# A change to a kernel

A Trainium2 kernel in raw Bass. Each change is traced through the code before it is run; then its result is given, and at the end why.

## The inputs

From the reference program:

~~~python
D_MODEL = 1024
BATCH = 1
SEQ = 256
DEPTH = 1
D_RNN = 1024
RNN_BLOCKS = 8
RNN_BLOCK_W = D_RNN // RNN_BLOCKS
CONV_W = 4
LRU_C = 8.0
N_HEADS = 8
HEAD_DIM = 128
D_ATTN = N_HEADS * HEAD_DIM
ROT_DIM = HEAD_DIM // 4
ROPE_THETA = 500000.0
DILATED_GROUPS = ((128, 1), (512, 4), (2048, 16))
NEG_INF = -1e30
IN_WIDTHS = (D_RNN, D_RNN, D_ATTN, D_ATTN, D_ATTN, D_ATTN, D_MODEL, D_MODEL)
D_IN = sum(IN_WIDTHS)
IN_SPLITS = [int(s) for s in np.cumsum(IN_WIDTHS)[:-1]]
NORM_EPS = 1e-6
DEPTH_2 = 2
PLE_DIM = 256
D_FF = 2816
EPS = 1e-6
ROPE_THETA_2 = 10000.0
RET_THETA = 10000.0
N_NORMS = 7
A_HEADS = 4
A_DK = 128
A_DV = 128
A_CHUNK = 64
B_Q_HEADS = 8
B_KV_HEADS = 2
B_HEAD_DIM = 64
B_WINDOW = 128
B_BLOCK = 128
C_HEADS = 4
C_DK = 256
C_DV = 512
C_CHUNK = 128
N_EVEN = (DEPTH_2 + 1) // 2
N_ODD = DEPTH_2 // 2
A_KW = A_HEADS * A_DK
A_VW = A_HEADS * A_DV
B_QW = B_Q_HEADS * B_HEAD_DIM
B_KW = B_KV_HEADS * B_HEAD_DIM
EVEN_IN = 2 * A_KW + 2 * A_VW + B_QW + 2 * B_KW
def setup_inputs(seed=0):
    out = dict(first_inputs(seed))
    for name, value in second_inputs(seed + 1).items():
        if name != "x":
            out[name + "_2"] = value
    return out
def setup_inputs(seed=0):
    import zlib
    import numpy as np
    out = dict(_drawn_inputs(seed))
    spreads = {}
    factors = {'g_norm': 8.0,
     'b_mod': 4.484,
     'b_gate': 27.388,
     'conv_b': 7.419,
     'b_a': 63.762,
     'b_x': 50.495,
     'hgrn_lb_2': 6.031}
    for name, (base, spread) in spreads.items():
        noise = np.random.default_rng([zlib.crc32(name.encode()), seed]).standard_normal(out[name].shape)
        drawn = base * np.exp(spread * noise) if base else spread * noise
        out[name] = __import__('jax').numpy.asarray(drawn.astype(out[name].dtype))
    for name, factor in factors.items():
        out[name] = (out[name] * factor).astype(out[name].dtype)
    return out
~~~

## The kernel

This version passes the check below. Parts that the changes do not touch are left out, as marked.

~~~python
import math
from contextlib import ExitStack
import numpy as np
import concourse.bass as bass
from concourse import mybir
from concourse.alu_op_type import AluOpType as ALU
F32 = mybir.dt.float32
F32R = mybir.dt.float32r
I32 = mybir.dt.int32
ACT = mybir.ActivationFunctionType
AX_X = mybir.AxisListType.X
P = 128
SEQ, D = 256, 1024
TOK = SEQ // P
KC = D // P
UNIT = 2048
RING = 4
BANK = 512
# ... lines 19 to 32 left out
C_HEADS, C_DK, C_DV = 4, 256, 512
FREQ1, FREQB, FREQC = ROT1 // 2, B_HD // 2, C_DK // 2
FREQS = FREQ1 + FREQB + FREQC
ROPE1 = slice(0, FREQ1)
ROPEB = slice(FREQ1, FREQ1 + FREQB)
ROPEC = slice(FREQ1 + FREQB, FREQS)
# ... lines 39 to 59 left out
FIRST_ORDER = ((0, 0), (0, 1), (1, 0), (1, 1), (2, 0), (3, 0), (2, 1), (3, 1))
MOD_PE = ((0, 2), (0,))
MOD_DVE = ((1, 3, 4, 5, 6, 7), (1, 2, 3, 4, 5, 6, 7))
EVEN_TURNS = ("q0 k0 q1 k1 f0 g0 p0 p4 p1 p5 f1 g1 p2 p6 p3 p7 s0 s1 h0 h1").split()
SWA_SCORES = (11, 13, 15, 17)
# ... lines 65 to 71 stand in the diff
ATT_SPLITS = {25: (0, 1), 28: (2, 3)}
COL, _at = {}, 0
for _name, _n in (("c", 8), ("g_norm", 8), ("b_mod", 16), ("conv_w", 32), ("conv_b", 8), ("b_a", 8),
                  ("b_x", 8), ("lam", 8), ("lb", 8)):
    COL[_name] = _at
# ... lines 77 to 79 left out
def build(nc, io):
    with ExitStack() as ctx:
        def sem(name):
            return ctx.enter_context(nc.semaphore(name))
# ... lines 84 to 96 left out
        xn = sb("xn", [P, TOK, D])
        feeds = sb("feeds", [P, 2, KC, SEQ], F32R)
        feed_hi, feed_lo = feeds[:, 0, :, :], feeds[:, 1, :, :]
# ... lines 100 to 105 left out
        c_act = sb("c_act", [P, KC])
        mod = sb("mod", [P, 16])
        scale_g = sb("scale_g", [P, KC])
        sp8 = sb("sp8", [P, KC])
        nsp8 = sb("nsp8", [P, KC])
# ... lines 111 to 131 left out
        tiny = sb("tiny", [P, 10, KC])
# ... lines 133 to 230 left out
        qcT = sb("qcT", [P, KC, SEQ])
        kcT = sb("kcT", [P, KC, SEQ])
        feed2_hi = placed("feed2_hi", [P, KC, SEQ], F32R, pool_at)
        feed2_lo = placed("feed2_lo", [P, KC, SEQ], F32R, pool_at + 4 * KC * SEQ)
        junk_c = placed("junk_c", [P, TOK, D], F32, base[0])
        vc_hi = sb("vc_hi", [P, TOK, C_HEADS, C_DV], F32R)
        sgc = sb("sgc", [P, TOK, C_HEADS, C_DV])
# ... lines 238 to 245 left out
        turn = ctx.enter_context(nc.psum_tensor("turn", [P, 2, BANK], F32))
# ... lines 247 to 271 left out
        moved = [sem(f"moved{i}") for i in range(2)]
# ... lines 273 to 291 left out
        scores_ready, scores_read = sem("scores_ready"), sem("scores_read")
        probs_ready, probs_turned, probs_moved = sem("probs_ready"), sem("probs_turned"), sem("probs_moved")
        mixed, mixed_read = sem("mixed"), sem("mixed_read")
        gate_zeroed, gate_bias = sem("gate_zeroed"), sem("gate_bias")
        gateb_ready, gateb_moved = sem("gateb_ready"), sem("gateb_moved")
        silu_done = sem("silu_done")
# ... lines 298 to 303 stand in the diff
        ea_ready, ebd_in, keys_ready = sem("ea_ready"), sem("ebd_in"), sem("keys_ready")
        sink_in, sink_exp = sem("sink_in"), sem("sink_exp")
        even_consts, swa_scored, swa_max, swa_p = sem("even_consts"), sem("swa_scored"), sem("swa_max"), sem("swa_p")
        swa_mixed, pt_ready, q_silu, hgrn_out = sem("swa_mixed"), sem("pt_ready"), sem("q_silu"), sem("hgrn_out")
        sq_ready, sqm_ready, rstdm_ready, silu_ready, gated = (
            sem("sq_ready"), sem("sqm_ready"), sem("rstdm_ready"), sem("silu_ready"), sem("gated"))
# ... lines 310 to 313 left out
        def lanes(t):
            return slice(P * t, P * t + P)
        def wait_rest(engine, u, it=None):
            engine.wait_ge(lo_ready, u + 1 if it is None else it * RING + (u + 1))
        def mod_source(half, r):
            pair, part = r // 2, slice(D * (r % 2), D * (r % 2) + D)
            if half == 0:
                return mod_raw[:, pair, part]
            return mod_raw[:, RING + 2 + pair, part] if pair < 2 else mod_more[:, pair - 2, part]
        def by_kind(ap, half):
            return ap.rearrange("p (s f) -> p s f", s=2)[:, :, 4 * half:4 * half + 4]
        def mod_count(half, r):
            return half * len(MOD_DVE[0]) + MOD_DVE[half].index(r) + 1
# ... lines 327 to 332 stand in the diff
            return [ap[:, P * i:P * i + P] for i in range(n)]
        gates_at = []
        block = ctx.enter_context(nc.Block())
        @block.scalar
        def _(act):
            n = {"u": 0, "e": [0, 0], "first": 0, "used": 0, "tb": 0, "ss": 0, "h": 0, "ple": 0, "mix": 0, "pre": 0,
                 "scaled": 0, "made": 0}
            def hi(times=1, it=None):
                for _ in range(times):
# ... lines 342 to 345 left out
                    more = 0 if it is None else it
# ... lines 347 to 352 left out
                    act.activation(whi[:, u % RING, :], raw[:, u % RING, :], ACT.Copy).then_inc(hi_ready, 1)
            def sums(t, units=RING, it=None):
                n["e"][t] += 1
                if t == 0:
                    n["first"] += 1
                    act.wait_ge(first_sums, n["first"] if it is None else it + n["first"])
                else:
                    n["used"] += units
                    act.wait_ge(unit_used, n["used"] if it is None else it * RING + n["used"])
# ... lines 362 to 364 left out
            def square_sum(src, junk):
                i = n["ss"] % 4
                n["ss"] += 1
                act.activation(junk, src, ACT.Square, accum_out=ss[:, i:i + 1]).then_inc(ss_ready, 1)
# ... lines 369 to 373 left out
            def next_turn(it=None):
                b, k = n["tb"] % 2, n["tb"] // 2
                n["tb"] += 1
                act.wait_ge(turned[b], (0 if it is None else it) + (k + 1))
                return b
            def feed(dst, t, parts=2):
                for i in range(parts):
                    b = next_turn()
                    act.activation(dst[:, 4 * i:4 * i + 4, lanes(t)],
                                   turn[:, b, :].rearrange("p (c s) -> p c s", c=4), ACT.Copy).then_inc(fed_hi, 1)
# ... lines 384 to 386 left out
            def load_gains(dst, src, signal):
                act.dma_start(dst[:, :], src.partition_broadcast(P)).then_inc(signal, 16)
            def first_rows():
                act.wait_ge(rstd_ready, 1)
                act.activation(xn[:, 0, :], h[:, 0, :], ACT.Copy, scale=rs[:, 0:1]).then_inc(x_staged[0], 1)
            def first_feed(half, t):
                b = next_turn()
                act.wait_ge(mod_done, half + 1)
                for c in range(4):
                    f = 4 * half + c
                    act.activation(full[:, f, lanes(t)], turn[:, b, P * c:P * c + P], ACT.Identity,
                                   bias=mod[:, f:f + 1], scale=scale_g[:, f:f + 1])\
                        .then_inc(moved[b] if c == 3 else first_full, 1)
                act.wait_ge(first_full, 3 * (2 * half + t + 1))
                act.wait_ge(moved[b], half + 1)
                part = (slice(None), slice(4 * half, 4 * half + 4), lanes(t))
                act.activation(feed_hi[part], full[part], ACT.Copy).then_inc(fed_hi, 1)
            act.wait_ge(setup_loaded, 16)
            act.activation(c_act[:, :], cols[:, COL["c"]:COL["c"] + KC], ACT.Silu).then_inc(c_ready, 1)
# ... lines 406 to 417 left out
            def block1_sums(g, t):
                if g in (G_Q, G_K):
                    sums(t)
                    act.activation(xn[:, t, :], acc[t][:, :], ACT.Copy).then_inc(acc_free[t], 1)
                elif g == G_V:
                    sums(t)
                    act.activation(v1[:, t, :], acc[t][:, :], ACT.Copy).then_inc(acc_free[t], 1)
                elif g == G_XZ0:
                    sums(t)
                    act.activation(xn[:, t, 0:BANK], acc[t][:, 0:BANK], ACT.Copy).then_inc(staged_act, 1)
# ... lines 428 to 436 left out
                elif g == G_OA:
                    sums(t)
                    act.wait_ge(rnn_out, 2)
                    act.activation(feed_hi[:, :, lanes(t)], sz[:, :, lanes(t)], ACT.Copy).then_inc(rnn_fed_hi, 1)
# ... lines 441 to 472 left out
            def block1_turned(g, t):
                if g in (G_Q, G_K):
# ... lines 475 to 477 left out
                    act.activation(dst[:, 4:8, lanes(t)], turn[:, b, :].rearrange("p (c s) -> p c s", c=4),
                                   ACT.Copy).then_inc(moved[b], 1)
                elif g == G_XZ0:
                    b = next_turn()
                    act.activation(xr[:, :, CONV_W - 1 + P * t:CONV_W - 1 + P * t + P],
                                   turn[:, b, :].rearrange("p (c s) -> p c s", c=4), ACT.Copy).then_inc(moved[b], 1)
                    n["tb"] += 1
                    if t == TOK - 1:
                        act.wait_ge(moved[b], n["tb"] // 2)
# ... lines 487 to 490 left out
            def gates(half, which):
                for pair in range(2):
# ... lines 493 to 501 left out
                    last.then_inc(moved[b], 1)
                if which == 1:
                    for b in range(2):
                        act.wait_ge(moved[b], n["tb"] // 2)
# ... lines 506 to 588 left out
            def embed(layer):
                act.wait_ge(ple_loaded, 16 * (layer + 1))
                act.activation(pT_hi[layer][:, :, :], pT[layer][:, :, :], ACT.Copy).then_inc(ple_hi, 1)
            def ffn(second, layer):
# ... lines 593 to 596 left out
                def hidden(t):
                    b = next_turn()
                    act.activation(hid_hi[:, 0:4, lanes(t)], turn[:, b, :].rearrange("p (c s) -> p c s", c=4),
                                   ACT.Copy).then_inc(fed_hi, 1)
                def tile_gate(it=None):
                    n["scaled"] += 1
                    act.wait_ge(gate_scaled, n["scaled"] if it is None else it * 2 + n["scaled"])
                    act.activation(sgl[:, :, 0, :], sgl[:, :, 0, :], ACT.Silu).then_inc(silu_done, 1)
                def tile_rest(c, it=None):
                    n["e"][c] += 1
                    if c == 0:
                        n["first"] += 1
                        act.wait_ge(first_sums, n["first"] if it is None else it * 2 + n["first"])
                    else:
                        n["used"] += 2
                        act.wait_ge(unit_used, n["used"] if it is None else it * RING + n["used"])
                    both = acc[c][:, :].rearrange("p (i x n) -> p i x n", i=2, x=2)
                    act.activation(sgl[:, c, :, :], both[:, :, 1, :], ACT.Copy).then_inc(rest_copied, 1)
                def tile_hi(j, it=None):
                    n["made"] += 1
                    act.wait_ge(hid_made, n["made"] if it is None else it * 2 + n["made"])
                    at = slice(2 * j, 2 * j + 2) if it is None else bass.ds(it * 4 + 2 * j, 2)
                    act.activation(hid_hi[:, at, :], hid[:, :, 0, :], ACT.Copy).then_inc(fed_hi, 1)
# ... lines 620 to 753 left out
            def even():
                act.wait_ge(even_loaded, 16 * 5)
                act.activation(bias_r[:, :], bias_b[:, :], ACT.Copy).then_inc(even_consts, 1)
                act.activation(ident_r[:, :], ident[:, :], ACT.Copy).then_inc(even_consts, 1)
                turns0 = n["tb"] + 2
                def arrived(name):
                    use = turns0 + EVEN_TURNS.index(name)
                    act.wait_ge(turned[use % 2], use // 2 + 1)
                    return use % 2
                def received(name):
                    use = turns0 + EVEN_TURNS.index(name)
                    act.wait_ge(moved[use % 2], use // 2 + 1)
# ... lines 766 to 798 left out
                def probs_turned(k):
                    if k:
                        act.wait_ge(swa_mixed, 2 * k)
                    for j in range(2):
                        b = arrived(f"p{k + 4 * j}")
                        act.activation(pt2[:, j, :], turn[:, b, 0:3 * P], ACT.Copy).then_inc(pt_ready, 1)
                def fed(name, chunk, t):
                    b = arrived(name)
                    act.activation(feed_hi[:, chunk:chunk + 4, lanes(t)],
                                   turn[:, b, :].rearrange("p (c s) -> p c s", c=4), ACT.Copy).then_inc(fed_hi, 1)
# ... lines 809 to 859 left out
                act.activation(pp[1][:, 0, :], acc[0][:, :], ACT.Copy).then_inc(acc_free[0], 1)
# ... lines 861 to 866 left out
                act.activation(pp[1][:, 1, :], acc[1][:, :], ACT.Copy).then_inc(acc_free[1], 1)
# ... lines 868 to 878 left out
                feed(feed_hi, 0)
# ... lines 880 to 887 left out
            def odd():
                heads0 = A_HEADS
                feed(feed_hi, 1)
                load_gains(gpost, io["norm_g"][1, 3:4, :], post_loaded)
                load_gains(gpre, io["norm_g"][1, 4:5, :], pre_loaded)
                def evacuate(g, t):
                    if g == ODD_Q:
                        pre_scale(t)
                    sums(t)
                    heads = acc[t][:, :].rearrange("p (a d) -> p a d", a=2)
                    if g in (ODD_Q, ODD_K):
                        act.activation(xn[:, t, :], acc[t][:, :], ACT.Identity, scale=pre_rs[:, t:t + 1])\
                            .then_inc(acc_free[t], 1)
                    elif g in (ODD_G0, ODD_G1):
                        first = 2 * (g - ODD_G0)
                        act.activation(sgc[:, t, first:first + 2, :], heads, ACT.Silu, scale=pre_rs[:, t:t + 1])\
                            .then_inc(acc_free[t], 1)
                        gates_at.append(n["e"][t])
                    else:
                        first = 2 * (g - ODD_V0)
                        act.activation(vc_hi[:, t, first:first + 2, :], heads, ACT.Identity, scale=pre_rs[:, t:t + 1])\
                            .then_inc(vc_rounded, 1)
                def attention_hi(a):
                    act.wait_ge(aux_read, heads0 + a + 1)
                    act.activation(att_hi[:, a, :], att_c[:, a, :], ACT.Copy).then_inc(att_rounded, 1)
                def squares(k):
                    act.wait_ge(ret_mixed, k + 1)
                    t = k % TOK
# ... lines 916 to 935 stand in the diff
                        evacuate(g, 0)
                    if s != 53 and g < ODD_O1 and j in (5, 6, 7) or j == 0 and g:
                        hi()
                    if s in ODD_TURNS:
                        n["tb"] += 1
                        b = next_turn()
                        act.activation((qcT if s < 15 else kcT)[:, 4:8, lanes(ODD_TURNS[s])],
                                       turn[:, b, :].rearrange("p (c s) -> p c s", c=4), ACT.Copy)\
                            .then_inc(moved[b], 1)
# ... lines 945 to 954 left out
        def _(sp):
            sp.dma_start(setup[:, :], io["setup"]).then_inc(setup_loaded, 16)
            for pair in (0, 1):
                sp.dma_start(mod_raw[:, pair, :], io["units"][pair]).then_inc(mod_loaded[pair], 16)
            sp.dma_start(h[:, 0, :], io["x"][lanes(0), :]).then_inc(x_loaded[0], 16)
            for pair in (2, 3):
                sp.dma_start(mod_raw[:, pair, :], io["units"][pair]).then_inc(mod_loaded[pair], 16)
# ... lines 962 to 966 left out
            for pair in (2, 3):
                sp.dma_start(mod_more[:, pair - 2, :], io["units"][4 + pair]).then_inc(mod_loaded[4 + pair], 16)
# ... lines 969 to 994 left out
            for t in range(TOK):
                for half in range(2):
                    part = slice(BANK * half, BANK * half + BANK)
                    sp.wait_ge(normed, 2 * (TOK * (stages - 1) + t) + half + 1)
                    sp.dma_start(io["out"][lanes(t), part], h[:, t, part]).then_inc(stored, 16)
            sp.wait_ge(stored, 16 * 2 * TOK)
        @block.gpsimd
        def _(pool):
# ... lines 1003 to 1007 left out
            def rstd(times=1):
                for _ in range(times):
# ... lines 1010 to 1052 left out
            for layer in range(2):
# ... lines 1054 to 1063 left out
                else:
                    pool.wait_ge(odd_loaded, 16 * 2)
                    for pair in range(2):
                        for t in range(TOK):
                            pool.wait_ge(acc_free[t], gates_at[TOK * pair + t])
                            part = sgc[:, t, 2 * pair:2 * pair + 2, :]
# ... lines 1070 to 1081 left out
        def _(dve):
# ... lines 1083 to 1090 left out
            def lo(times=1, it=None):
                for _ in range(times):
# ... lines 1093 to 1096 left out
                    dve.wait_ge(hi_ready, u + 1 if it is None else it * RING + (u + 1))
                    dve.tensor_tensor(wlo[:, u % RING, :], raw[:, u % RING, :],
                                      whi[:, u % RING, :].bitcast(F32), ALU.subtract).then_inc(lo_ready, 1)
            def sums(t, units=RING, it=None):
                n["e"][t] += 1
                if t == 0:
                    n["first"] += 1
                    dve.wait_ge(first_sums, n["first"] if it is None else it + n["first"])
                else:
                    n["used"] += units
                    dve.wait_ge(unit_used, n["used"] if it is None else it * RING + n["used"])
# ... lines 1108 to 1110 left out
            def next_turn(it=None):
                b, k = n["tb"] % 2, n["tb"] // 2
                n["tb"] += 1
                dve.wait_ge(turned[b], k + 1 if it is None else it + (k + 1))
                return b
            def take(dst, b=None, columns=4 * P, groups=4):
                b = next_turn()
                src = turn[:, b, 0:columns]
                dve.tensor_copy(dst, src.rearrange("p (c s) -> p c s", c=groups) if groups > 1 else src)\
                    .then_inc(moved[b], 1)
                return b, (n["tb"] - 1) // 2 + 1
            def feed(dst, hi_part, t, parts=2):
                for i in range(parts):
                    b = next_turn()
                    n["fed"] += 1
                    dve.wait_ge(fed_hi, n["fed"])
                    part = (slice(None), slice(4 * i, 4 * i + 4), lanes(t))
                    dve.tensor_tensor(dst[part], turn[:, b, :].rearrange("p (c s) -> p c s", c=4),
                                      hi_part[part].bitcast(F32), ALU.subtract).then_inc(moved[b], 1)
# ... lines 1130 to 1141 left out
            def scale_out(t, src, dst, factor=1.0):
# ... lines 1143 to 1146 left out
                dve.scalar_tensor_tensor(dst, src, factor, gpost[:, :], ALU.mult, ALU.mult).then_inc(acc_free[t], 1)
# ... lines 1148 to 1180 left out
            dve.tensor_tensor(tiny[:, 9, 0:A_HEADS], cols[:, COL["lb"]:COL["lb"] + A_HEADS],
                              cols[:, COL["lb"] + A_HEADS:COL["lb"] + 2 * A_HEADS], ALU.subtract).then_inc(lam_abs, 1)
            n["rs"] += 1
            def mod_products(half, rows):
                dst, kinds = mod_part[:, D * half:D * half + D], ((0, BANK), (BANK, D))
                for r in rows:
                    dve.wait_ge(mod_loaded[4 * half + r // 2], 16)
                    src, c = mod_source(half, r), c_act[:, r:r + 1]
                    if r == MOD_DVE[half][0]:
                        dve.tensor_scalar(dst, src, c, None, ALU.mult).then_inc(mod_used, 1)
                    elif r < KC - 1:
                        dve.scalar_tensor_tensor(dst, src, c, dst, ALU.mult, ALU.add).then_inc(mod_used, 1)
# ... lines 1193 to 1213 left out
            def mod_ended(half):
# ... lines 1215 to 1219 left out
                part = slice(4 * half, 4 * half + 4)
# ... lines 1221 to 1223 left out
            def first_rest(half, t):
# ... lines 1225 to 1227 left out
                part = (slice(None), slice(4 * half, 4 * half + 4), lanes(t))
# ... lines 1229 to 1257 left out
            def reduced(table, shift):
# ... lines 1259 to 1270 left out
                src = ang
                for part in parts:
                    mark(dve.scalar_tensor_tensor(red[:, :, :], trn[:, :, :], -part, src[:, :, :], ALU.mult, ALU.add))
                    settle()
                    src = red
# ... lines 1276 to 1329 left out
            def block1_sums(g, t):
# ... lines 1331 to 1342 left out
                elif g == G_OA:
# ... lines 1344 to 1347 left out
                    dve.tensor_tensor(feed_lo[:, :, lanes(t)], sz[:, :, lanes(t)],
                                      feed_hi[:, :, lanes(t)].bitcast(F32), ALU.subtract).then_inc(rnn_fed, 1)
# ... lines 1350 to 1402 left out
            def gated_input(half):
                for b, k in gates_moved:
                    dve.wait_ge(moved[b], k)
# ... lines 1406 to 1424 left out
            def scan(half):
# ... lines 1426 to 1432 left out
                for b, k in z_moved:
                    dve.wait_ge(moved[b], k)
# ... lines 1435 to 1437 left out
                part = sz[:, 4 * half:4 * half + 4, :]
                dve.tensor_tensor(part, part, out[:, :, :], ALU.mult).then_inc(rnn_out, 1)
# ... lines 1440 to 1541 left out
            def ffn(second, layer):
# ... lines 1543 to 1550 left out
                def hidden(t):
# ... lines 1552 to 1554 left out
                    dve.tensor_tensor(hid_lo[:, 0:4, lanes(t)], turn[:, b, :].rearrange("p (c s) -> p c s", c=4),
                                      hid_hi[:, 0:4, lanes(t)].bitcast(F32), ALU.subtract).then_inc(moved[b], 1)
                def tile_sum(c, it=None):
# ... lines 1558 to 1560 left out
                    dve.wait_ge(rest_copied, n["rest"] if it is None else it * 4 + n["rest"])
                    dve.tensor_tensor(sgl[:, c, :, :], both[:, :, 0, :], sgl[:, c, :, :], ALU.add).then_inc(acc_free[c], 1)
                def tile_scale(it=None):
                    for c in range(2):
                        dve.wait_ge(acc_free[c], n["e"][c] if it is None else it * 2 + n["e"][c])
# ... lines 1566 to 1568 left out
                def tile_product(it=None):
                    n["silu"] += 1
                    dve.wait_ge(silu_done, n["silu"] if it is None else it * 2 + n["silu"])
                    dve.tensor_tensor(hid[:, :, 0, :], sgl[:, :, 0, :], sgl[:, :, 1, :], ALU.mult).then_inc(hid_made, 1)
                    n["made"] += 1
                    dve.wait_ge(hid_made, n["made"] if it is None else it * 2 + n["made"])
                def tile_lo(j, it=None):
                    n["fed"] += 1
                    dve.wait_ge(fed_hi, n["fed"] if it is None else it * 2 + n["fed"])
# ... lines 1578 to 1602 left out
                dve.wait_ge(moved[row_moved[0]], row_moved[1])
# ... lines 1604 to 1703 left out
            def even():
# ... lines 1705 to 1711 left out
                def arrived(name):
                    use = turns0 + EVEN_TURNS.index(name)
                    dve.wait_ge(turned[use % 2], use // 2 + 1)
                    return use % 2
                def turned_in(name, dst, columns=4 * P):
                    b = arrived(name)
                    src = turn[:, b, 0:columns]
                    dve.tensor_copy(dst, src.rearrange("p (c s) -> p c s", c=4) if columns > P else src)\
                        .then_inc(moved[b], 1)
                def fed(name, chunk, t):
# ... lines 1722 to 1724 left out
                    part = (slice(None), slice(chunk, chunk + 4), lanes(t))
                    dve.tensor_tensor(feed_lo[part], turn[:, b, :].rearrange("p (c s) -> p c s", c=4),
                                      feed_hi[part].bitcast(F32), ALU.subtract).then_inc(moved[b], 1)
# ... lines 1728 to 1739 left out
                def head_out(k):
# ... lines 1741 to 1746 left out
                    for j in range(2):
                        i = k + 4 * j
                        use = turns0 + EVEN_TURNS.index(f"p{i}")
                        dve.wait_ge(swa_mixed, 2 * k + j + 1)
                        dve.tensor_tensor(ymix[:, :, BANK + B_HD * i:BANK + B_HD * i + B_HD],
                                          turn[:, use % 2, 3 * P:].rearrange("p (t d) -> p t d", t=TOK),
                                          rden[:, i, :].rearrange("p (t o) -> p t o", o=1).to_broadcast([P, TOK, B_HD]),
                                          ALU.mult).then_inc(moved[use % 2], 1)
# ... lines 1755 to 1807 left out
                dve.tensor_tensor(by_chunk(ebd),
                                  by_chunk(fT)[:, :, A_CHUNK - 1:A_CHUNK].to_broadcast([P, n_ch, A_CHUNK]),
                                  by_chunk(fT), ALU.subtract).then_inc(ebd_in, 1)
# ... lines 1811 to 1867 left out
                feed(feed_lo, feed_hi, 0)
# ... lines 1869 to 1873 left out
            def odd():
                feed(feed_lo, feed_hi, 1)
# ... lines 1876 to 1880 left out
                def attention_lo(a):
                    dve.wait_ge(att_rounded, a + 1)
                    dve.tensor_tensor(att_lo[:, a, :], att_c[:, a, :], att_hi[:, a, :].bitcast(F32), ALU.subtract)\
                        .then_inc(att_split, 1)
                def values_lo(g, t):
# ... lines 1886 to 1891 left out
                    dve.scalar_tensor_tensor(vc_lo[:, t, :, :],
                                             acc[t][:, :].rearrange("p (a d) -> p a d", a=2), pre_rs[:, t:t + 1],
                                             vc_hi[:, t, first:first + 2, :].bitcast(F32), ALU.mult, ALU.subtract)\
# ... lines 1895 to 1899 left out
                def gate_out(k):
                    pair, t = k // TOK, k % TOK
                    dve.wait_ge(rstdm_ready, TOK + k + 1)
                    dve.wait_ge(gated, TOK + k + 1)
                    for e in range(2):
                        y = sgc[:, t, 2 * pair + e, :]
                        ins = dve.scalar_tensor_tensor(y, aux[:, e, :], rsm[:, k, e:e + 1], y, ALU.mult, ALU.mult)
                        if e == 0:
# ... lines 1908 to 1913 stand in the diff
                        take((qcT if s < 15 else kcT)[:, 0:4, lanes(ODD_TURNS[s])])
                        n["tb"] += 1
                    if j == 4 and g <= ODD_K:
                        turned_in(0)
                    elif j == 4 and g < ODD_V0:
# ... lines 1919 to 1929 stand in the diff
                            attend(a)
                    if s - 2 in ATT_SPLITS:
                        for a in ATT_SPLITS[s - 2]:
                            attention_lo(a)
                    if g < ODD_O1 and j in (6, 7) or j == 0 and g:
# ... lines 1935 to 1937 left out
                    elif j == 0 and 1 <= g <= ODD_V0:
                        no_sums(1)
                    elif j == 0 and ODD_V0 < g <= ODD_V1 + 1:
                        values_lo(g - 1, 1)
                    if s in ODD_TURNS and j != 4:
                        take((qcT if s < 15 else kcT)[:, 0:4, lanes(ODD_TURNS[s])])
                        n["tb"] += 1
# ... lines 1945 to 1954 left out
        def _(pe):
            n = {"u": 0, "e": [0, 0], "tb": 0, "h": 0, "dve": 0, "act": 0, "aux": 0, "normed": 0, "split": 0}
            def ready(t, it=None):
                if n["e"][t]:
                    pe.wait_ge(acc_free[t], n["e"][t] if it is None else it + n["e"][t])
# ... lines 1960 to 1967 left out
            def wide(u, i, t, it=None):
                s, out = u % RING, acc[t][:, BANK * (i // 2):BANK * (i // 2) + BANK]
                for k in range(4):
                    c, w = 4 * (i % 2) + k, slice(BANK * k, BANK * k + BANK)
                    rounded(out, feed_hi[:, c, lanes(t)], feed_lo[:, c, lanes(t)], whi[:, s, w], c == 0)
                rest(u, t, it)
                for k in range(4):
                    c, w = 4 * (i % 2) + k, slice(BANK * k, BANK * k + BANK)
                    last = pe.matmul(out, feed_hi[:, c, lanes(t)], wlo[:, s, w], start=False, stop=c == KC - 1)
                return last
            def narrow(u, t):
                s, out = u % RING, acc[t][:, BANK:BANK + 256]
                for c in range(KC):
                    rounded(out, feed_hi[:, c, lanes(t)], feed_lo[:, c, lanes(t)], whi[:, s, 256 * c:256 * c + 256], c == 0)
                rest(u, t)
                for c in range(KC):
                    last = pe.matmul(out, feed_hi[:, c, lanes(t)], wlo[:, s, 256 * c:256 * c + 256], start=False,
                                     stop=c == KC - 1)
                return last
            def deep(u, i, t, xh, xl, chunk, first, last):
                s = u % RING
                for k in range(2):
                    for half in range(2):
                        w = slice(D * k + BANK * half, D * k + BANK * half + BANK)
# ... lines 1992 to 1994 left out
                for k in range(2):
                    for half in range(2):
                        w = slice(D * k + BANK * half, D * k + BANK * half + BANK)
# ... lines 1998 to 2000 left out
            def unit(u, t, it=None):
                if t == 0:
                    pe.wait_ge(hi_ready, u + 1 if it is None else it * RING + (u + 1))
# ... lines 2004 to 2011 left out
            def turns(parts, it=None):
                b, k = n["tb"] % 2, n["tb"] // 2
                n["tb"] += 1
                if k:
                    pe.wait_ge(moved[b], k if it is None else it + k)
# ... lines 2017 to 2019 left out
            def all_moved(it=None):
                for use in (n["tb"] - 1, n["tb"] - 2):
                    pe.wait_ge(moved[use % 2], use // 2 + 1 if it is None else it + (use // 2 + 1))
            def feed_rows(rows, signal=None, name=None):
                if signal is not None:
                    n[name] += 1
                    pe.wait_ge(signal, n[name])
                turns(chunks(rows[:, 0:BANK]))
                turns(chunks(rows[:, BANK:D]))
# ... lines 2029 to 2035 left out
            def group_wide(kinds, hooks, it=None):
                u0 = n["u"]
# ... lines 2038 to 2048 left out
            def group_deep(count, xh, xl, chunk, first, last, hooks):
                u0 = n["u"]
# ... lines 2051 to 2070 left out
            def mod_sums(half):
                pe.wait_ge(shift_part, half + 1)
                for f in range(KC):
                    if f == KC // 2:
                        pe.wait_ge(mod_used, mod_count(half, KC - 1))
# ... lines 2076 to 2149 left out
            def gates(half, which):
                pe.wait_ge(block1_loaded, 16 * 4)
                pe.wait_ge(conv_done, half + 1)
                for pair in range(2):
                    b, k = n["tb"] % 2, n["tb"] // 2
                    n["tb"] += 1
                    pe.wait_ge(moved[b], k)
# ... lines 2157 to 2160 left out
            def head_scores(i):
                if i == 0:
                    for b in range(2):
                        pe.wait_ge(moved[b], keys_turned[0])
# ... lines 2165 to 2191 left out
            for s in range(4, SLOTS):
# ... lines 2193 to 2222 left out
                if g == G_XZ1:
                    c, u0 = s // 2 % 2, RING * g + 2 * t
# ... lines 2225 to 2247 left out
            def ffn(second, layer):
# ... lines 2249 to 2254 left out
                def tile(it=None, hook=None):
                    u0 = n["u"]
# ... lines 2257 to 2289 left out
            def embedding(layer):
                all_moved()
                u0 = n["u"]
# ... lines 2293 to 2322 left out
            def even():
                u0 = n["u"]
                n["u"] += U_EVEN
                turns0 = n["tb"] + 2
                evacuated = list(n["e"])
# ... lines 2328 to 2330 left out
                def received(name):
                    use = turns0 + EVEN_TURNS.index(name)
                    pe.wait_ge(moved[use % 2], use // 2 + 1)
# ... lines 2334 to 2342 left out
                def query(t):
                    pe.wait_ge(acc_free[t], evacuated[t] + 2)
# ... lines 2345 to 2424 left out
                for s, (kind, k, i, t) in enumerate(slots):
# ... lines 2426 to 2439 left out
                    if s in SWA_MIXES:
                        swa_mix(SWA_MIXES.index(s))
# ... lines 2442 to 2447 left out
                    if s in SWA_TURNS:
                        swa_turns(SWA_TURNS.index(s))
                    if s in SWA_SCORES:
                        swa_scores(SWA_SCORES.index(s))
# ... lines 2452 to 2457 left out
                    if kind == "ple0":
# ... lines 2459 to 2461 left out
                    if kind == "ple1" and t == 0:
                        pe.wait_ge(ple_lo, 2)
                    if i == 0 and kind in ("out_swa", "out_hgrn"):
                        received(("s" if kind == "out_swa" else "h") + str(t))
                    u = u0 + k
                    unit(u, t)
                    if kind == "ple0":
                        rest(u, t)
                    if kind == "swa" and i == 2:
                        ins = narrow(u, t)
                    elif kind in ("swa", "fq", "ig"):
                        ins = wide(u, i, t)
                    elif kind == "ple1":
                        ins = deep(u, 0, t, pT_hi[1], pT_lo[1], 0, True, True)
                    elif kind == "ple0":
                        ins = embed(u, t)
                    else:
                        chunk = (4 if kind == "out_swa" else 0) + 2 * i
                        ins = deep(u, i, t, feed_hi, feed_lo, chunk, kind == "out_swa" and i == 0,
                                   kind == "out_hgrn" and i == 1)
                    if kind == "ple0" and t == 0:
                        ins.then_inc(ple_done, 1)
                    else:
                        ends(ins, t, kind == "ple1" or (kind, i) in (("swa", 2), ("fq", 3), ("ig", 3), ("out_hgrn", 1)))
            def odd():
# ... lines 2487 to 2497 left out
                def mix(k):
                    pair, t = k // TOK, k % TOK
                    if k == 0:
                        pe.wait_ge(att_split, C_HEADS)
                    else:
                        pe.wait_ge(ret_taken, k)
                    pe.wait_ge(acc_free[t], evacuated[t] + ODD_V0 + pair + 1)
                    for e in range(2):
                        a = 2 * pair + e
                        for c in range(t + 1):
                            part = slice(P * (t + c), P * (t + c) + P)
# ... lines 2509 to 2524 stand in the diff
                    u = u0 + RING * g + i
                    if i == 0 and g <= ODD_O0:
                        ready(t)
                    if s == 3:
                        feed_normed(xn[:, 1, :])
                    if s == 4:
                        all_moved()
                    if s in ODD_TURNS:
                        feed_rows(xn[:, ODD_TURNS[s], :], staged_dve, "dve")
                    if s in ODD_HEADS:
# ... lines 2535 to 2542 stand in the diff
                        fed(2 * (g - ODD_O0) + t)
                    if s == 8 * ODD_O1 + 6:
                        normed_rows()
                    unit(u, t)
                    if g <= ODD_V1:
                        ins = wide(u, i, t)
                    else:
                        xh, xl = (feed2_hi, feed2_lo) if g == ODD_O0 else (feed_hi, feed_lo)
# ... lines 2551 to 2592 left out
def kernel(**inputs):
# ... lines 2594 to 2600 left out
    half = [slice(0, BANK), slice(BANK, D)]
# ... lines 2602 to 2612 left out
    even_kv = even_in[:, 5 * kw:].reshape(KC, P, 256).transpose(1, 0, 2).reshape(1, P, UNIT)
# ... lines 2614 to 2659 left out
~~~

## The check

Each version is built for the chip and then run in the instruction-level simulator with its race detector on. The run must end, and the outputs must be finite and agree with the reference within bounds. A version can fail by a data race, a semaphore race, a deadlock, NaN or inf, wrong values, a read of memory that it has not written, or a refusal by the build. The simulator fills memory that was never written with NaN and refuses most reads of bytes that still belong to an earlier tile.

## Change 1, to the kernel above

~~~diff
--- before.py
+++ after.py
@@ -65,7 +65,7 @@
 SWA_TURNS = (14, 16, 19, 21)
 SWA_MIXES = (15, 17, 20, 22)
 ODD_Q, ODD_K, ODD_G0, ODD_G1, ODD_V0, ODD_V1, ODD_O0, ODD_O1 = range(8)
-RET_TURNS, RET_MIXES = (43, 48, 52, 57), (38, 43, 48, 52)
+RET_STORES, RET_LOADS, RET_FEEDS, RET_MIXES = (42, 47, 51, 56), (44, 48, 52, 57), (46, 49, 53, 57), (38, 43, 48, 52)
 RET_SQUARES, RET_OUT = (39, 44, 48, 53), (41, 46, 50, 55)
 ODD_TURNS = {7: 0, 12: 1, 15: 0, 20: 1}
 ODD_HEADS = {23: (0, 1), 25: (2, 3)}
@@ -298,6 +298,8 @@
         z_ready = sem("z_ready")
         v_ready = sem("v_ready")
         att_rounded, att_split, vc_rounded = sem("att_rounded"), sem("att_split"), sem("vc_rounded")
+        out_blocked, out_stored, out_turned = sem("out_blocked"), sem("out_stored"), sem("out_turned")
+        out_fed_hi, out_fed = sem("out_fed_hi"), sem("out_fed")
         ret_mixed, ret_taken = sem("ret_mixed"), sem("ret_taken")
         aux_ready, aux_read = sem("aux_ready"), sem("aux_read")
         f_sig, logs_ready, b_ready = sem("f_sig"), sem("logs_ready"), sem("b_ready")
@@ -327,6 +329,19 @@
         MODS_USED = len(MOD_DVE[0]) + len(MOD_DVE[1])
         def wait_gate_used(engine, r):
             engine.wait_ge(mod_used, MODS_USED + r + 1)
+        turned_blocks = nc.dram_tensor("turned_blocks", (2 * TOK, P, D), F32, kind="Internal").ap()
+        def by_blocks(ap, b):
+            return ap.rearrange("p (c b i) -> p b c i", b=4, i=P // 4) if b is None else \
+                ap.rearrange("(a i) (b e) -> b i a e", a=4, b=4)[b]
+        def gated_out(k):
+            return sgc[:, k % TOK, 2 * (k // TOK):2 * (k // TOK) + 2, :].rearrange("p a d -> p (a d)")
+        def out_feeds(k, i):
+            def by_column(ap):
+                return ap.rearrange("p c (a j) -> p c a j", a=4)
+            hi_part, lo_part = (feed2_hi, feed2_lo) if k < TOK else (feed_hi, feed_lo)
+            part = (slice(None), slice(4 * i, 4 * i + 4), lanes(k % TOK))
+            src = gated_out(k).rearrange("p (a c j) -> p c a j", a=4, c=KC)[:, 4 * i:4 * i + 4]
+            return src, by_column(hi_part[part]), by_column(lo_part[part])
         def by_two(ap):
             return ap.rearrange("p (i n) -> p i n", i=2)
         def chunks(ap, n=4):
@@ -916,20 +931,34 @@
                     act.activation(xn[:, t, 0:C_DV], aux[:, 0, :], ACT.Square, accum_out=ssm[:, k, 0:1])
                     act.activation(xn[:, t, C_DV:], aux[:, 1, :], ACT.Square, accum_out=ssm[:, k, 1:2])\
                         .then_inc(sqm_ready, 1)
+                def store_blocks(k):
+                    act.wait_ge(out_blocked, k + 1)
+                    act.dma_start(turned_blocks[k], xn[:, k % TOK, :]).then_inc(out_stored, 16)
+                def load_blocks(k):
+                    act.wait_ge(out_stored, 16 * (k + 1))
+                    for b in range(4):
+                        act.dma_start(gated_out(k)[32 * b:32 * b + 32, :].rearrange("p (a e) -> p a e", a=4),
+                                      by_blocks(turned_blocks[k], b)).then_inc(out_turned, 16)
+                def out_hi(k):
+                    act.wait_ge(out_turned, 16 * 4 * (k + 1))
+                    for i in range(2):
+                        y, hi_part, _ = out_feeds(k, i)
+                        act.activation(hi_part, y, ACT.Copy).then_inc(out_fed_hi, 1)
                 for s in range(8 * ODD_O1 + 2):
                     g, j = s // 8, s % 8
-                    if s in RET_TURNS:
-                        k = RET_TURNS.index(s)
-                        if s % 8 == 0:
-                            evacuate(g - 1, 1)
-                        feed(feed2_hi if k < TOK else feed_hi, k % TOK)
-                    elif j == 0 and 1 <= g <= ODD_V1:
+                    if j == 0 and 1 <= g <= ODD_V1 + 1:
                         evacuate(g - 1, 1)
                     if s == 53:
                         hi()
                     if s in ATT_SPLITS:
                         for a in ATT_SPLITS[s]:
                             attention_hi(a)
+                    if s in RET_STORES:
+                        store_blocks(RET_STORES.index(s))
+                    if s in RET_LOADS:
+                        load_blocks(RET_LOADS.index(s))
+                    if s in RET_FEEDS:
+                        out_hi(RET_FEEDS.index(s))
                     if s in RET_SQUARES:
                         squares(RET_SQUARES.index(s))
                     if j == 4 and g <= ODD_V1:
@@ -1908,6 +1937,15 @@
                             mark(ins)
                             settle()
                     ins.then_inc(ret_taken, 1)
+                def out_blocks(k):
+                    dve.wait_ge(ret_taken, k + 1)
+                    dve.transpose(xn[:, k % TOK, :].rearrange("p (b c i) -> p b c i", b=4, c=KC),
+                                  by_blocks(gated_out(k), None)).then_inc(out_blocked, 1)
+                def out_lo(k):
+                    for i in range(2):
+                        y, hi_part, lo_part = out_feeds(k, i)
+                        dve.wait_ge(out_fed_hi, 2 * k + i + 1)
+                        dve.tensor_tensor(lo_part, y, hi_part.bitcast(F32), ALU.subtract).then_inc(out_fed, 1)
                 for s in range(8 * ODD_O1 + 2):
                     g, j = s // 8, s % 8
                     if s in ODD_TURNS and j == 4:
@@ -1919,11 +1957,11 @@
                         no_sums(0)
                     elif j == 4 and g <= ODD_V1:
                         values_lo(g, 0)
-                    if s in RET_TURNS:
-                        k = RET_TURNS.index(s)
-                        feed(*((feed2_lo, feed2_hi) if k < TOK else (feed_lo, feed_hi)), k % TOK)
                     if s in RET_OUT:
                         gate_out(RET_OUT.index(s))
+                        out_blocks(RET_OUT.index(s))
+                    if s in RET_FEEDS:
+                        out_lo(RET_FEEDS.index(s))
                     if s in ODD_HEADS:
                         dve.wait_ge(odd_loaded, 16 * 2)
                         for a in ODD_HEADS[s]:
@@ -2509,16 +2547,10 @@
                             last = three(aux[:, e, :], att_hi[:, a, part], att_lo[:, a, part],
                                          vc_hi[:, c, a, :], vc_lo[:, c, e, :], c == 0, c == t)
                     last.then_inc(ret_mixed, 1)
-                def turned_out(k):
-                    pair, t = k // TOK, k % TOK
-                    pe.wait_ge(ret_taken, k + 1)
-                    uses[k] = n["tb"], n["tb"] + 1
-                    feed_rows(sgc[:, t, 2 * pair:2 * pair + 2, :].rearrange("p a d -> p (a d)"))
                 def fed(k):
-                    for use in uses[k]:
-                        pe.wait_ge(moved[use % 2], use // 2 + 1)
+                    pe.wait_ge(out_fed, 2 * (k + 1))
                 all_moved()
-                uses, u0, evacuated = {}, n["u"], list(n["e"])
+                u0, evacuated = n["u"], list(n["e"])
                 n["u"] += 8 * RING
                 for s in range(8 * (ODD_O1 + 1)):
                     g, t, i = s // 8, s // 4 % 2, s % 4
@@ -2535,8 +2567,6 @@
                         if ODD_HEADS[s][0] == 0:
                             all_moved()
                         scores(ODD_HEADS[s])
-                    if s in RET_TURNS:
-                        turned_out(RET_TURNS.index(s))
                     if s in RET_MIXES:
                         mix(RET_MIXES.index(s))
                     if i == 0 and g >= ODD_O0:
~~~

### Trace

1. The hunks in order.
   - Constants: `RET_TURNS` becomes `RET_STORES` (42,47,51,56), `RET_LOADS` (44,48,52,57) and `RET_FEEDS` (46,49,53,57). `RET_MIXES` is unchanged.
   - Five new semaphores.
   - DRAM scratch `turned_blocks` [4,128,1024] and the views `by_blocks`, `gated_out`, `out_feeds`.
   - ScalarE: `store_blocks`, `load_blocks`, `out_hi`. The two-turn `feed` is gone and `evacuate(g-1,1)` has a new condition.
   - VectorE: `out_blocks` (a transpose into `xn`) and `out_lo` replace `feed`.
   - TensorE: `turned_out` is removed and `fed` waits on `out_fed`.

2. Index arithmetic. Call the gated rows y[token, feature].
   - The view `p (c b i) -> p b c i` with b=4, i=32 gives c=8, so feature = 128c+32b+i.
   - The 32x32 block transpose gives xn[32a+i, 256b+32c+j] = y[32a+j, 128c+32b+i]. The innermost dimension is 32, so each block is one run.
   - Load b writes gated_out[32b+i, 256a+32c+j] from DRAM row 32a+i, column 256b+32c+j.
   - With q=32b+i, partition q holds y[token 32a+j, feature 128c+q].
   - `out_feeds` splits (a c j) into [p,c,a,j], and the destination's 128 tokens into (a j). At c=7, a=3, j=31 the source column is 768+224+31=1023, token 127. The layout is what the removed turn produced.

3. Operand legality.
   - The transpose is SBUF to SBUF in 32x32 blocks, the form the Trainium skill gives for VectorE (VectorE: DVE Perf Modes). Both views are [128,4,8,32] F32.
   - Each load has 32 partitions on dim 0, start partitions 0/32/64/96, and steps inside the row afterwards. DRAM absorbs the cross-partition step.
   - Both DMAs move F32 to F32, so ScalarE's queue needs no cast.
   - The split operands are [128,4,4,32] on all sides; `bitcast` keeps 4 bytes. No PSUM is involved.

4. Does the transpose read settled data? `gate_out` settles after e=0, and e=1 carries `ret_taken`. `dve.wait_ge(ret_taken, k + 1)` then precedes the transpose, so VectorE does not depend on its own queue order.

5. Is `xn` free when the transpose writes it?
   - `squares(k)` uses xn[:,t] as scratch and ends in `sqm_ready`; `gate_out(k)` waits on `rstdm_ready`, the statistic made from it.
   - For k=2 the same half was read by store 0. ScalarE waits `out_stored >= 16` in slot 44, before `squares(2)` in slot 48.
   - For k=3, load 1 waits 32 in slot 48 (the load line stands above the squares line), and `squares(3)` is in slot 53. Each overwrite follows the completed store.

6. Could DMA counts mix?
   - Store 0 (slot 42) is awaited at 44, before store 1 at 47. Store 1 is awaited at 48, before store 2 at 51. Store 2 is awaited at 52, before store 3 at 56. Only one is in flight, so 16, 32, 48, 64 are unambiguous.
   - Loads add 64 per k: 44 awaited at 46, 48 at 49, 52 at 53, and 57 in the same slot by the later feeds line. All four DMAs of a group are awaited together and no later group is outstanding.
   - The full increment means landed data, as the Trainium skill says (DMA: Bandwidth & Descriptors). That covers both the DRAM write-then-read and the SBUF reads.

7. Is the load's overwrite of `sgc` safe? Store waits `out_blocked >= k+1`, raised by the transpose that read those bytes. Load comes after the store on the same sequencer. Pool's other pair occupies other columns. VectorE's `out_lo` waits `out_fed_hi` 2k+i+1, raised only after ScalarE saw `out_turned`; for k=3 these are 7 and 8. The chain reaches the DMA.

8. Could the new feed writes hit operands TensorE still reads? With `turned_out` gone its ordering must come from elsewhere.
   - k=2 writes `feed_hi` lanes(0) in ScalarE slot 53. Its chain runs back through `ret_taken` 3 to `mix(2)` in TensorE slot 48, after the slot-47 matmul, the last V1 reader of `feed_hi`. Matmuls complete in program order by the Trainium skill (TensorE: Matmul & The Clock Gate). O0 reads `feed2`.
   - k=3 follows `mix(3)` in slot 52.
   - k=0 writes `feed2` in slot 46, after `squares(1)` waited `ret_mixed` 2, hence TensorE slot 43, no earlier than before. k=1 in slot 49 follows `squares(2)` and TensorE slot 48. The aliases keep at least the old ordering.

9. Turn and count bookkeeping. TensorE drops 4x2 turns, ScalarE and VectorE drop 4x2 `next_turn` calls each, so bank parity agrees. ScalarE drops 8 `fed_hi` increments and VectorE drops 8 from `n["fed"]`. `uses` leaves together with its only readers. TensorE's `out_fed` targets are 2, 4, 6, 8 against two increments per k.

10. The `evacuate` condition. Formerly slots 8 to 40 went through the elif and slot 48 through RET_TURNS. Now `1 <= g <= ODD_V1 + 1` covers 8, 16, 24, 32, 40, 48. Same six calls, none doubled.

11. Deadlock through the in-order queues?
   - First: DVE 41 transposes, ACT 42 stores, ACT 44 loads, then `squares(1)` needs PE 43, whose `mix(1)` needs `ret_taken` 1 from DVE 41. ACT 46 makes hi 0; DVE 46 makes lo 0; PE 48 runs `mix(2)` needing `ret_taken` 2 from DVE 46, then `fed(0)` needing 2.
   - Middle: ACT 48 evacuates after PE 47, then loads 1, then `squares(2)` needs `mix(2)`. ACT and DVE 49 give `out_fed` 4. DVE 50 gates k=2, PE 52 runs `mix(3)` and `fed(1)`. ACT 53 first does `hi()`, needing ring use from PE 52, which needs nothing later than DVE 50. Then out_hi 2 and `squares(3)`; DVE 53 gives 6.
   - Last: DVE 55 gates k=3, ACT 56 stores, ACT 57 loads and rounds, DVE 57 raises 8, PE 60 needs 8. PE 56 to 59 need weights from hi slots 53 to 56 and `out_fed` 6. ACT's `hi()` in 56 looks back to PE 55. Both loops run through slot 57, so the k=3 calls occur. No cycle.

12. Left over. The total of semaphores and the builder's own tests on the transpose cannot be formed from the printed lines. No SBUF is added; DRAM grows by 2 MiB. Post-loop users of the t=1 half of `xn`, which store 3 reads, follow O1, whose last half needs `out_fed` 8 and so store 3.

13. Weighing. The riskiest new access is the in-place DMA load into `sgc` after a trip through DRAM, with `xn` reused two steps later. `act.wait_ge(out_blocked, k + 1)` and `act.wait_ge(out_stored, 16 * (k + 1))` close it. The permutation returns the same operand and the slot order is acyclic. The forecast is a pass, with slight doubt left for a build test of the 4-D transpose.

Verdict before the run: it passes the check (chance of passing: 86 in 100).

### Result

The version passed the check. It also gave the right result on a Trainium2 chip.

## Why change 1 passed

A near version deadlocked:

~~~text
DeadlockException: Deadlock detected!
simulate(): machine quiescent with 20 timeline(s) still parked — deadlock:
  core 0 I-11012: parked on SemWait { wait: SyncWait { sync_type: semaphore, id: 115, ant_name: Some("lo_ready"), wait_mode: sem_ge_reg, wait_value: None, wait_reg: Some("SP_tmp_1892") }, receive_overhead_ns: 0 }
  core 0 I-1527: parked on SemWait { wait: SyncWait { sync_type: semaphore, id: 199, ant_name: Some("out_blocked"), wait_mode: sem_ge_imm, wait_value: Some(3), wait_reg: None }, receive_overhead_ns: 4 }
[cut]
~~~

From that version to this one:

~~~diff
--- before.py
+++ after.py
@@ -947,5 +947,5 @@
                 for s in range(8 * ODD_O1 + 2):
                     g, j = s // 8, s % 8
-                    if j == 0 and 1 <= g <= ODD_V1:
+                    if j == 0 and 1 <= g <= ODD_V1 + 1:
                         evacuate(g - 1, 1)
                     if s == 53:
~~~

Deleting the `RET_TURNS` branch could most easily have lost an evacuation. That branch also held `evacuate(g - 1, 1)` for slot 48, because the old `elif j == 0 and 1 <= g <= ODD_V1` stopped at slot 40. The line `if j == 0 and 1 <= g <= ODD_V1 + 1:` restores that call, so slots 8 to 48 make all six.

The near version kept the bound `ODD_V1`. At slot 48 ScalarE then never rounded the last quarter of `vc_hi` (t=1, heads 2 and 3) or raised `vc_rounded` for it. VectorE calls `values_lo(g - 1, 1)` in that slot; its wait is left out, so the likely reading is that it parked there. It then never reached `out_blocks(2)` in slot 50. ScalarE stopped in slot 51 at `act.wait_ge(out_blocked, k + 1)` with k=2, which is the printed `out_blocked` wait for 3. The parked `lo_ready` wait likely follows from VectorE making no more low parts.

The new path is ordered by `ret_taken`, `out_blocked`, `out_stored`, `out_turned`, `out_fed_hi` and `out_fed`. The block transpose, store and four loads return each 128-feature chunk to the partitions the old turns gave it. The deciding rule comes from the code: every wait needs its matching increment. The skill page on DMA adds that only the full count means landed data.

The trace in hindsight. The forecast was right. Step 10 decided it: it counted slots 8, 16, 24, 32, 40 and 48 and found the same six calls, exactly where the near version fell short. Steps 4 to 7 closed the data path and step 11 the slot order. Step 11's "needing ring use from PE 52" and "looks back to PE 55" rest on the body of `hi`, which is left out, and the closing remark of step 12 on later users of `xn` rests on left-out lines. The result settles the doubts of steps 12 and 13 about the semaphore total and the 4-D transpose; the correct chip result is a separate report from the simulator pass.

To carry over. When a change deletes a branch in a slot loop, list every call that the branch made besides its main one and the exact slots it covered, then recount those calls against the widened condition that replaces it.
